# A change to a kernel

A Trainium2 kernel in raw Bass. Each change is traced through the code before it is run; then its result is given, and at the end why.

## The inputs

From the reference program:

~~~python
D_MODEL = 1024
BATCH = 1
SEQ = 256
DEPTH = 1
GRID_W = 64
CTX_LEN = 256
N_MIXERS = 2
N_HEADS = 16
HEAD_DIM = D_MODEL // N_HEADS
NA_MAX_ROWS = 8
NA_COLS = 16
POOL_SIZES = (2, 4, 8, 16)
N_POOL_GROUPS = len(POOL_SIZES)
POOL_GROUP_DIM = D_MODEL // N_POOL_GROUPS
N_EXPERTS = 32
TOP_K = 4
D_EXPERT = D_MODEL
SWIGLU_LIMIT = 7.0
SWIGLU_ALPHA = 1.702
RMS_EPS = 1e-6
N_ATTN_LAYERS = (DEPTH + N_MIXERS - 1) // N_MIXERS
N_POOL_LAYERS = DEPTH // N_MIXERS
kernel_name = 'hybrid_natten_pool_moe_dit'
_drawn_inputs = setup_inputs
def setup_inputs(seed: int = 0) -> dict:
    key = jax.random.key(seed)
    ks = jax.random.split(key, 20)
    f32 = jnp.float32
    D = D_MODEL
    nrm = lambda k, shape, s: jax.random.normal(k, shape, f32) * s
    return {
        'x': nrm(ks[0], (BATCH, SEQ, D), 1.0),
        'c': nrm(ks[1], (BATCH, D), 1.0),
        'ctx': nrm(ks[2], (BATCH, CTX_LEN, D), 1.0),
        'c_ctx': nrm(ks[3], (D,), 1.0),
        'ada_w': nrm(ks[4], (DEPTH, D, 6 * D), 0.5 * D ** -0.5),
        'ada_b': nrm(ks[5], (DEPTH, 6 * D), 0.02),
        'norm_g': 1.0 + nrm(ks[6], (DEPTH, 4, D), 0.05),
        'na_w_qkv': nrm(ks[7], (N_ATTN_LAYERS, D, 3 * D), D ** -0.5),
        'na_w_o': nrm(ks[8], (N_ATTN_LAYERS, D, D), D ** -0.5),
        'na_rpb': nrm(ks[9], (N_ATTN_LAYERS, N_HEADS, 2 * NA_MAX_ROWS - 1, 2 * NA_COLS - 1), 0.1),
        'pool_w': nrm(ks[10], (N_POOL_LAYERS, N_POOL_GROUPS, POOL_GROUP_DIM, POOL_GROUP_DIM), POOL_GROUP_DIM ** -0.5),
        'pool_b': nrm(ks[11], (N_POOL_LAYERS, N_POOL_GROUPS, POOL_GROUP_DIM), 0.02),
        'pool_scale': 1.0 + nrm(ks[12], (N_POOL_LAYERS, D), 0.1),
        'moe_w_router': nrm(ks[13], (DEPTH, D, N_EXPERTS), D ** -0.5),
        'moe_b_router': nrm(ks[14], (DEPTH, N_EXPERTS), 0.01),
        'moe_w_up': nrm(ks[15], (DEPTH, N_EXPERTS, D, 2 * D_EXPERT), D ** -0.5),
        'moe_b_up': nrm(ks[16], (DEPTH, N_EXPERTS, 2 * D_EXPERT), 0.02),
        'moe_w_down': nrm(ks[17], (DEPTH, N_EXPERTS, D_EXPERT, D), D_EXPERT ** -0.5),
        'moe_b_down': nrm(ks[18], (DEPTH, N_EXPERTS, D), 0.02),
    }
def setup_inputs(seed=0):
    import zlib
    import numpy as np
    out = dict(_drawn_inputs(seed))
    spreads = {}
    factors = {'na_rpb': 4.332, 'moe_b_up': 8.0, 'moe_b_down': 8.0, 'moe_b_router': 2.778}
    for name, (base, spread) in spreads.items():
        noise = np.random.default_rng([zlib.crc32(name.encode()), seed]).standard_normal(out[name].shape)
        drawn = base * np.exp(spread * noise) if base else spread * noise
        out[name] = __import__('jax').numpy.asarray(drawn.astype(out[name].dtype))
    for name, factor in factors.items():
        out[name] = (out[name] * factor).astype(out[name].dtype)
    return out
~~~

## The kernel

This version passes the check below. Parts that the changes do not touch are left out, as marked.

~~~python
from contextlib import ExitStack
import concourse.bass as bass
import numpy as np
from concourse import mybir
from concourse.alu_op_type import AluOpType as ALU
F32 = mybir.dt.float32
F32R = mybir.dt.float32r
BF16 = mybir.dt.bfloat16
I32 = mybir.dt.int32
ACT = mybir.ActivationFunctionType
AX = mybir.AxisListType
P = 128
D = 1024
TOK = 256
CTX = 256
KC = D // P
HEADS, HD = 16, 64
# ... lines 18 to 26 left out
SECOND = E - 1
# ... lines 28 to 30 left out
NCOL = FIXED + 1 + MAX_EXTRA + 1
# ... lines 32 to 35 left out
HALF = 512
RING = 12
ADA0, KK, VV, ADA1, WO = 0, 12, 16, 20, 28
EXP = ADA1 + 4
ADA2 = (32, 33, 34, 35, 36, 37, 38, 44)
SUMS = (20, 21, 22, 23, 32, 33, 24, 34, 25, 35, 26, 36, 27, 37, 38, 44)
QQ = (4, 7, 10, 11)
ADA0_CHUNKS = ((0, 1), (2, 3), (5, 6), (8, 9))
ADA0_FREED = (2, 4, 7, 10)
# ... lines 45 to 50 stand in the diff
          w_up, b_up, w_down, b_down, out):
    with ExitStack() as st:
        def sb(name, shape, dt=F32):
            return st.enter_context(nc.sbuf_tensor(name, shape, dt))
# ... lines 55 to 57 left out
        def sem(name):
            return st.enter_context(nc.semaphore(name))
        pair = [st.enter_context(nc.psum_tensor(f"pair{i}", [P, 2, HALF], F32)) for i in range(4)]
        bank = [pair[i // 2][:, i % 2, :] for i in range(8)]
        ring_low = also("ring_low", [P, RING, 2048])
        ring = sb("ring", [P, RING, 2048])
        kT_mem = sb("kT_mem", [P, KC * 512])
        tokens = sb("tokens", [P, 4, D])
        extra = sb("extra", [P, 3 * D])
# ... lines 67 to 77 left out
        q_mem = sb("q_mem", [P, KC * TOK])
# ... lines 79 to 81 left out
        v_mem = sb("v_mem", [P, 4 * D])
        v = v_mem[:, :].rearrange("p (t d) -> p t d", t=4)
        xT = v_mem[:, 0:512].rearrange("p (j s) -> p j s", j=4)
        glu = v_mem[:, 512:1024]
        lin = v_mem[:, 1024:1536]
        sig = v_mem[:, 1536:2048]
        act = v_mem[:, 2048:2560]
        aT = v_mem[:, 2560:3072].rearrange("p (j s) -> p j s", j=4)
        y_high, y_low = v_round[:, 3072:3584], hT_low_mem[:, 512:1024]
        combT = v_round[:, 3584:3840].rearrange("p (t s) -> p t s", t=2)
        comb_gates = v_mem[:, 3840:4096]
        wr2 = v_mem[:, 3072:3328].rearrange("p (k e) -> p k e", k=KC)
# ... lines 94 to 100 stand in the diff
        late_high = also("late_high", [P, 4 * D])
        late = sb("late", [P, 4 * D])
        for i in range(4):
            mod_high.append(also("mod_high", [P, D]) if i == 3 else late_high[:, D * i:D * i + D])
# ... lines 105 to 114 stand in the diff
        wtmp = extra[:, 0:2 * GRID_W].rearrange("p (i c) -> p i c", i=2)
        grow = pT_mem[0:2 * KC, 640:768]
# ... lines 117 to 121 left out
        w_high = [pT_high[:, :], gain_high]
        ident = sb("ident", [P, P])
        ones = sb("ones", [P, P])
        before = sb("before", [P, P])
# ... lines 126 to 131 left out
        gcol = sb("gcol", [P, 2 * KC])
        ada_rows = sb("ada_rows", [2 * KC, P])
# ... lines 134 to 172 left out
        expert_in = [sem(f"expert_in{j}") for j in range(PER)]
        last_in, last_up_in = sem("last_in"), sem("last_up_in")
        ring_free = sem("ring_free")
        split_step, x_split, ctx_high, ctx_split = sem("split_step"), sem("x_split"), sem("ctx_high"), sem("ctx_split")
        w_split, split_used = sem("w_split"), sem("split_used")
        in_g0, gcol_ready, cols_ready = sem("in_g0"), sem("gcol_ready"), sem("cols_ready")
        rowsT_done, mod_dve, mod_act = sem("rowsT_done"), sem("mod_dve"), sem("mod_act")
# ... lines 180 to 185 stand in the diff
        consts = sem("consts")
        dve_step = sem("dve_step")
# ... lines 188 to 195 stand in the diff
        bias_ready, bias_used = sem("bias_ready"), sem("bias_used")
        s_done, max_ready, exp_ready = sem("s_done"), sem("max_ready"), sem("exp_ready")
# ... lines 198 to 200 left out
        in_rows, colsT_done, wr_ready, logit0_done, logit0_ready = sem("in_rows"), sem("colsT_done"), sem("wr_ready"), sem("logit0_done"), sem("logit0_ready")
# ... lines 202 to 224 left out
        def expert_chunk_here(eng, p, j):
            eng.wait_ge(expert_in[j], p * 16 + 16)
        def slot_of(n):
            return (n + 8) % RING
        def tiles(b):
            rows = HALF_SLOTS if isinstance(b, int) and b < FIXED and PLACE_OF[b] in HALVES else SLOTS
# ... lines 231 to 243 stand in the diff
            else:
                eng.wait_ge(proj_done, KC // 2 + i - 8 + 1 - (i - 8) // 8)
# ... lines 246 to 249 left out
        def step_columns(s):
            return slot_of(step_chunk(s)), slice(D * (s % 2), D * (s % 2) + D)
# ... lines 252 to 257 left out
        def sums_past(n):
            return SUMS.index(n) + 1
# ... lines 260 to 267 left out
        def wchunk(n):
            return ring[:, slot_of(n), :]
        def wpair(n, i):
            return ring[:, slot_of(n + i // 2), D * (i % 2):D * (i % 2) + D]
        def load_bias(eng, h):
            s = h % BIAS_SLOTS
            for half in range(2):
                first = (h * RPB_ROWS + 5 - half) * RPB_COLS + 15 - (GRID_W - 1)
                src = bass.AP(rpb.tensor, first, [[1, GRID_W], [RPB_COLS, BIAS_ROWS], [1, GRID_W]])
                dst = bias[64 * half:64 * half + 64, s, :]
                eng.dma_start(dst.rearrange("p (i c) -> p i c", i=BIAS_ROWS), src).then_inc(in_bias[s], 16)
# ... lines 279 to 281 left out
        LAST_BANKS = ((6, 7), (0, 1))
        carried_rows = pair[3][:, :, :].rearrange("p a n -> p (a n)")
# ... lines 284 to 290 stand in the diff
            ada_k = ada_w[0].rearrange("(k p) n -> k p n", p=P)
            qkv_2k = w_qkv[0].rearrange("(j k p) n -> j p k n", p=P, k=2)
            wo_2k = w_o[0].rearrange("(j k p) n -> j p k n", p=P, k=2)
            def source(n):
                if n in QQ:
                    return qkv_2k[QQ.index(n), :, :, 0:D]
                if n < ADA1:
                    what = 1 + (n - KK) // 4
                    return qkv_2k[(n - KK) % 4, :, :, D * what:D * what + D]
                if n < WO:
                    return ada_k[n - ADA1, :, 2048:4096]
# ... lines 302 to 304 left out
            def load_modulation(x, i):
                n = ADA0_CHUNKS[x][i]
                rows = ada_w[0].rearrange("(i k p) n -> i p k n", p=P, k=4)[i]
                for kind in range(2):
                    c0 = D * kind + TOK * x
                    sp.dma_start(wpair(n, kind).rearrange("p (k c) -> p k c", k=4), rows[:, :, c0:c0 + TOK]).then_inc(slot_in[n % RING], 16)
            def load(n):
                if n in ADA2:
                    chain = group_of(n - RING)
                    sp.wait_ge(sums_done, sums_past(chain[chain.index(n - RING) + 1]))
                elif n >= RING:
                    sp.wait_ge(ring_free, n - RING + 1)
# ... lines 317 to 320 left out
                sp.dma_start(dst, src).then_inc(slot_in[n % RING], 16)
            sp.dma_start(tokens[:, 0:2, :], token_rows(x)).then_inc(in_x, 16)
# ... lines 323 to 326 left out
            sp.dma_start(tokens[:, 2:4, :], token_rows(ctx_in)).then_inc(in_ctx, 16)
# ... lines 328 to 332 left out
            sp.wait_ge(tr_done, 8)
            for i, n in enumerate((32, 33, 24, 34, 25, 35, 44, 26, 36, 27, 37, 28, 38, 29, 30, 31)):
                load(n)
                if i < BIAS_SLOTS:
                    load_bias(sp, i)
            up_2k = w_up[0].rearrange("e (j p k) n -> e j p (k n)", p=P, k=2)
            down_4k = w_down[0].rearrange("e (j p k) n -> e j p (k n)", p=P, k=4)
            def load_chunk(e, j, p):
                src = (up_2k[bass.ds(e, 1), j] if j < UPS else down_4k[bass.ds(e, 1), j - UPS])
                sp.dma_start(expert_chunk(p, j), src.rearrange("a p n -> (a p) n")).then_inc(expert_in[j], 16)
            def load_expert(e, p, chunks=range(PER)):
                for j in chunks:
# ... lines 345 to 373 stand in the diff
                load_expert(sp.value_load(whose_i[0:1, b:b + 1], min_val=0, max_val=E - 1), p)
            last_block = number_of_blocks(sp)
            with sp.Fori(FIXED, last_block) as b:
                e = sp.value_load(whose_i[0:1, bass.ds(b, 1)], min_val=0, max_val=E - 1)
                for j in range(PER - 1):
                    sp.wait_ge(ring_free, b * PER + (EXP + PER * (FIXED_PLACES - FIXED - 1) + j + 1))
                    if j != UPS - 1:
                        load_chunk(e, j, FIXED_PLACES)
                        continue
                    for half, landed in enumerate((expert_in[j], last_up_in)):
                        n = slice(2 * D * half, 2 * D * half + 2 * D)
                        rows = up_2k[bass.ds(e, 1), j].rearrange("a p n -> (a p) n")
                        sp.dma_start(expert_chunk(FIXED_PLACES, j)[:, n], rows[:, n]).then_inc(landed, 16)
                sp.wait_ge(ring_free, b * PER + (EXP + PER * (FIXED_PLACES - FIXED - 1) + PER))
                for half, landed in enumerate((expert_in[PER - 1], last_in)):
                    n = slice(2 * D * half, 2 * D * half + 2 * D)
                    rows = down_4k[bass.ds(e, 1), 1].rearrange("a p n -> (a p) n")
                    sp.dma_start(expert_chunk(FIXED_PLACES, PER - 1)[:, n], rows[:, n]).then_inc(landed, 16)
            for t in range(2):
                for i in range(2):
                    h = slice(HALF * i, HALF * i + HALF)
                    sp.wait_ge(fin_ready, 2 * t + (i + 1))
                    sp.dma_start(out[0][P * t:P * t + P, h], tmp[:, t, h]).then_inc(out_done, 16)
            sp.wait_ge(out_done, 64)
        @block.gpsimd
        def _(pool):
            g = nc.gpsimd
            n = 0
            g.memset(ones[:, :], 1.0).then_inc(pool_step, 1)
# ... lines 403 to 426 left out
            for r in range(2):
                for kind in range(2):
                    at = r + 64 * kind
                    pool.dma_start(adab[at:at + 33:32, 0, :].rearrange("j (x n) -> j x n", x=4), b0[kind]).then_inc(in_adab, 16)
# ... lines 431 to 454 left out
            pool.dma_start(br[:, :], b_router[0:1, :].to_broadcast([P, E])).then_inc(in_router, 16)
            for j in range(4):
# ... lines 457 to 468 stand in the diff
                rows8 = bias[:, s, :].rearrange("p (i c) -> p i c", c=GRID_W)
                g.tensor_tensor(rows8, rows8, wmask[:, :].unsqueeze(1).to_broadcast([P, BIAS_ROWS, GRID_W]),
# ... lines 471 to 477 stand in the diff
                    pr = probs[2 * (m % 2) + j]
# ... lines 479 to 487 stand in the diff
            powers(7, 1)
        @block.scalar
        def _(sc):
# ... lines 491 to 493 left out
            sc.dma_start(grow[0:KC, :], norm_g[0][0:1, :].rearrange("a (k p) -> (a k) p", p=P)).then_inc(in_g0, 16)
            sc.dma_start(grow[KC:2 * KC, :], norm_g[0][2:3, :].rearrange("a (k p) -> (a k) p", p=P)).then_inc(in_g0, 16)
            def squares(t):
                s.activation(kT_mem[:, D * t:D * t + D], tokens[:, t, :], ACT.Square,
# ... lines 498 to 505 left out
            s.activation(gcol[:, :], bank[1][:, 2 * KC:4 * KC], ACT.Copy).then_inc(gcol_ready, 1)
            s.activation(condT[:, :, 0:2], bank[1][:, 0:2 * KC].rearrange("p (r k) -> p k r", r=2),
                         ACT.Copy).then_inc(cond_ready, 1)
            def take_tokens(i):
                sc.wait_ge(tr_done, i + 1)
                t, k0 = i // 2, 4 * (i % 2)
                s.activation(hT[:, k0:k0 + 4, P * t:P * t + P], bank[TR_BANK[i]][:, :].rearrange("p (k t) -> p k t", k=4),
                             ACT.Copy).then_inc(tr_act, 1)
# ... lines 514 to 523 left out
            s.activation(v_mem[:, :], ones[:, 0:1].to_broadcast([P, 4 * D]), ACT.Copy, scale=0.0).then_inc(v_zero, 1)
            sc.wait_ge(v_zero, 1)
            sc.dma_start(v_mem[0:1, :], ada_b[0][2 * D:6 * D].rearrange("(a n) -> a n", a=1)).then_inc(in_adab_rest, 16)
# ... lines 527 to 538 left out
            for b in range(0, KC // 2, 2):
                sc.wait_ge(proj_done, b + 1)
                s.activation(two_rows(b), backwards(q_bank(b)), ACT.Copy, scale=HD ** -0.5).then_inc(proj_act, 1)
            def round_weights(s_):
                chunk_here(sc, step_chunk(s_))
                sc.wait_ge(split_used, s_ - 1)
                slot, cols = step_columns(s_)
                s.activation(w_high[s_ % 2], ring[:, slot, cols], ACT.Copy).then_inc(w_rounded, 1)
            for s_ in range(KC + 2, 2 * KC + 1):
                round_weights(s_)
            for i in range(8, 24, 2):
# ... lines 550 to 552 left out
                proj_here(sc, i)
                if i < 16:
# ... lines 555 to 563 stand in the diff
                    sc.wait_ge(pT_done, m - 1)
                for j in range(2):
                    s.activation(probs[2 * (m % 2) + j], pair[m % 2][:, j, :], ACT.Exp, bias=nmax[:, m % 2, j:j + 1],
                                 accum_out=psum_p[:, m % 2, j:j + 1]).then_inc(exp_ready, 1)
            def take_probsT(m):
                sc.wait_ge(pT_done, m + 1)
                if m >= 2:
                    sc.wait_ge(o_done, m - 1)
# ... lines 572 to 592 stand in the diff
            def take_exp_gate(t):
                sc.wait_ge(exp_gate_in, t + 1)
                s.activation(small[:, 8 + t, :], small[:, t, :], ACT.Exp, bias=nmax[:, 0, t:t + 1]).then_inc(exp_gate, 1)
            def take_x1T(t, half):
                i = 2 * t + half
                sc.wait_ge(x1T_done, i + 1)
                s.activation(x1T[:, 4 * half:4 * half + 4, P * t:P * t + P], bank[i][:, :].rearrange("p (k t) -> p k t", k=4),
                             ACT.Copy).then_inc(x1T_ready, 1)
            def take_part_logit(t):
                sc.wait_ge(part_logit_done, t + 1)
# ... lines 603 to 611 stand in the diff
                for i in range(2):
                    if (t, i) != (1, 1):
                        sc.wait_ge(wo_done, 2 * t + i + 1)
                    else:
                        sc.wait_ge(ring_free, EXP)
                    s.activation(junk[:, HALF * i:HALF * i + HALF], bank[4 + 2 * t + i][:, :], ACT.Square,
# ... lines 618 to 630 left out
            def take_xe(b):
                sc.wait_ge(gather_done, b + 1)
                s.activation(xe, bank[3][:, :], ACT.Copy).then_inc(xe_ready, 1)
            def take_xT(b):
                sc.wait_ge(xeT_done, b + 1)
                s.activation(xT, bank[3][:, :].rearrange("p (j s) -> p j s", j=4), ACT.Copy).then_inc(xT_ready, 1)
            take_xe(0)
            sc.wait_ge(gT_done, 1)
            s.activation(gT, bank[7][0:E, 0:TOK], ACT.Copy).then_inc(gT_ready, 1)
            take_xT(0)
            sc.wait_ge(rT_done, 1)
            s.activation(rT, bank[7][0:E, 0:TOK], ACT.Copy).then_inc(rT_ready, 1)
            def block_step(b, is_first=False, xT_first=True):
# ... lines 644 to 647 left out
                s.activation(comb_gates, bank[4][:, 0:TOK], ACT.Copy, accum_out=gate_slot[:, :]).then_inc(slot_gates, 1)
# ... lines 649 to 652 left out
                s.activation(aT[:, 2:4, :], bank[4][:, 0:TOK].rearrange("p (j s) -> p j s", j=2),
                             ACT.Copy).then_inc(aT_act, 1)
# ... lines 655 to 660 left out
                s.activation(y_high, bank[2][:, :], ACT.Copy, scale=gate_slot[:, 0:1]).then_inc(y_ready, 1)
# ... lines 662 to 678 left out
        def _(ve):
            d = nc.vector
            steps = [0]
            def step(ins):
                ins.then_inc(dve_step, 1)
                steps[0] += 1
# ... lines 685 to 690 stand in the diff
            ve.wait_ge(consts, 9)
            def make_turns():
# ... lines 693 to 715 left out
            def mean_squares(k, src, cols):
                d.tensor_scalar(ms[:, k, 0:cols], src, 1.0 / D, EPS, ALU.mult, ALU.add).then_inc(ms_ready, 1)
# ... lines 718 to 725 left out
            def sum_rows(i):
# ... lines 727 to 730 left out
                if k == 0:
                    ve.wait_ge(in_adab_rest, 16)
                    at = 0 if n == ADA1 else 2 * D
                    so_far = v_mem[:, at:at + 2 * D]
                else:
                    ve.wait_ge(sums_done, sums_past(chain[k - 1]))
                    so_far = wchunk(chain[k - 1])
                d.scalar_tensor_tensor(wchunk(n), wchunk(n), condT[:, k, 0:1], so_far, ALU.mult, ALU.add).then_inc(sums_done, 1)
            def add_rows(x_):
                n = slice(P * x_, P * x_ + P)
                ve.wait_ge(ring_free, ADA0_FREED[x_])
                ve.wait_ge(in_adab, 64)
                d.tensor_tensor(adab[:, 0, n], bank[x_ % 2][:, n], adab[:, 0, n], ALU.add).then_inc(rows_ready, 1)
            def take_columns(x_):
# ... lines 745 to 747 left out
                ve.wait_ge(rowsT_done, x_ + 1)
# ... lines 749 to 769 left out
            def split_weights(s):
                if s % 2 == 0:
                    chunk_here(ve, step_chunk(s))
                if s >= 2:
                    ve.wait_ge(split_used, s - 1)
# ... lines 775 to 778 left out
                else:
                    ve.wait_ge(w_rounded, s - KC - 1)
# ... lines 781 to 785 left out
            def take_projections(what):
                for i in range(8 * what + 1, 8 * what + 8, 2):
# ... lines 788 to 790 left out
                    else:
                        d.tensor_copy(v[:, (i - 16) // 2, HALF:D], bank[i % 8][:, :]).then_inc(proj_dve, 1)
# ... lines 793 to 814 left out
            split_weights(5)
            norm_tokens(1)
# ... lines 817 to 822 stand in the diff
            modulate_even(1, range(0, KC, 2))
            high_ctx(0)
# ... lines 825 to 834 left out
            for k in range(1, KC):
                split_weights(16 + k)
# ... lines 837 to 847 stand in the diff
                if t == 0:
                    ve.wait_ge(bias_ready, 2 * p + 2)
                sl, b0 = pair[m % 2][:, :, 0:256], 2 * p % BIAS_SLOTS
                d.tensor_tensor(sl, sl, bias[:, b0:b0 + 2, 2 * GRID_W * (1 - t):2 * GRID_W * (1 - t) + 256], ALU.add).then_inc(bias_used, 1)
                ve.wait_ge(bias_used, m + 1)
# ... lines 853 to 863 left out
            for m in range(DUOS):
                scores(m)
                if m >= 1:
# ... lines 867 to 891 stand in the diff
            step(d.tensor_copy(bup_part, bup))
# ... lines 893 to 903 stand in the diff
                ve.wait_ge(logit_done, t + 1)
# ... lines 905 to 909 left out
                step(d.memset(top[:, t, TOPK:8], NOT_A_LOGIT))
# ... lines 911 to 917 stand in the diff
                    h = slice(HALF * i, HALF * i + HALF)
                    d.tensor_tensor(tmp[:, t, h], bank[4 + 2 * t + i][:, :], gate1[:, h], ALU.mult).then_inc(mx_used, 1)
# ... lines 920 to 942 left out
            def make_pick(ranks, b):
                for t in range(2):
                    ins = d.tensor_scalar(pick[:, t, :], slot_no[:, 0, :], ranks[:, t, bass.ds(b, 1)], None, ALU.is_equal)
                ins.then_inc(pick_ready, 1)
            def make_comb(ranks, gates, b):
                for t in range(2):
                    ins = d.tensor_scalar(comb[:, t, :, :], slot_no[:, :, :], ranks[:, t, bass.ds(b, 1)],
                                          gates[:, t, bass.ds(b, 1)], ALU.is_equal, ALU.mult)
                ins.then_inc(comb_ready, 1)
            def make_bsel(b):
                d.tensor_copy(bsel, owner3[:, bass.ds(b, 1)].to_broadcast([3 * E, SLOTS])).then_inc(bsel_ready, 1)
# ... lines 954 to 967 left out
            for i in range(3):
                ins = d.tensor_scalar(owner3[E * i:E * i + E, 0:1], pmod[E * i:E * i + E, 0:1], 0.0, None, ALU.is_equal)
# ... lines 970 to 1004 left out
            for i in range(1, 3):
                ins = d.tensor_copy(owner3[E * i:E * i + E, :], owner)
# ... lines 1007 to 1011 left out
            ins = d.tensor_copy(gate_col[:, :, :], bank[5][:, 2 * NCOL:4 * NCOL].rearrange("p (t b) -> p t b", t=2))
            ins.then_inc(tables_ready, 1)
            ve.wait_ge(tables_ready, 1)
            def add_part(t, b, is_first=False, banks=(6, 7)):
                ve.wait_ge(part_done, b * 4 + (2 * t + 2))
                for n in range(2):
                    dst = acc[:, t, HALF * n:HALF * n + HALF]
                    if is_first:
                        d.tensor_copy(dst, bank[banks[n]][:, :]).then_inc(acc_done, 1 + (4 if (t, n) == (0, 0) else 0))
                    else:
                        d.tensor_tensor(dst, dst, bank[banks[n]][:, :], ALU.add).then_inc(acc_done, 1)
# ... lines 1023 to 1054 left out
            def gate_rows(t):
# ... lines 1056 to 1060 left out
                d.tensor_tensor(tmp[:, t, :], rows, gate2[:, :], ALU.mult).then_inc(gated, 1)
# ... lines 1062 to 1079 left out
        def _(pe):
            mm, tr = nc.tensor.matmul, nc.tensor.transpose
# ... lines 1082 to 1099 left out
            def ada_block(x_, halves=range(2)):
                for i in halves:
                    n = ADA0_CHUNKS[x_][i]
                    chunk_here(pe, n)
                    for k in range(4 * i, 4 * i + 4):
                        for j in range(4):
                            c0 = D * (j // 2) + TOK * (k % 4) + P * (j % 2)
                            last = mm(bank[x_ % 2][32 * j:32 * j + 32, P * x_:P * x_ + P], condT[:, k, :],
                                      wchunk(n)[:, c0:c0 + P], start=k == 0, stop=k == KC - 1)
                    last.then_inc(ring_free, 1)
            def turn_columns(x_):
# ... lines 1111 to 1120 stand in the diff
            ada_block(0, (1,))
# ... lines 1122 to 1136 left out
            def query_step(k, tiles=range(KC)):
# ... lines 1138 to 1142 left out
                for i in tiles:
                    for part, (w, h) in parts:
                        last = mm(q_bank(i // 2)[:, TOK * (i % 2):TOK * (i % 2) + TOK], w[:, P * i:P * i + P], h[:, 0:TOK],
                                  start=False, stop=False)
                        if part == 0 and i == KC - 1 and k % 2 == 1:
                            last.then_inc(ring_free, 1)
                    if i == KC - 1:
                        last.then_inc(split_used, 1)
                    if k == KC - 1 and i % 2 == 1:
                        mm(q_bank(i // 2), zeros[:, 0:P], zeros[:, P:P + HALF], start=False, stop=True).then_inc(proj_done, 1)
# ... lines 1153 to 1171 left out
            for s in range(KC, 3 * KC):
                what, k = s // KC, s % KC
                parts = parts_of(s)
                for i in range(8):
# ... lines 1176 to 1180 left out
                    for part, (w, h) in parts:
# ... lines 1182 to 1188 left out
                        if part == 0 and i == 7 and k % 2 == 1:
                            last.then_inc(ring_free, 1)
                    if i == 7:
                        last.then_inc(split_used, 1)
# ... lines 1193 to 1211 left out
            def mix(m):
# ... lines 1213 to 1216 left out
                for kc in range(4):
                    for j in range(2):
                        h = 2 * p + j
                        last = mm(bank[6][HD * j:HD * j + HD, P * t:P * t + P], v[:, kc, HD * h:HD * h + HD],
# ... lines 1221 to 1226 left out
            for m in range(DUOS):
                if m >= 1:
# ... lines 1229 to 1251 stand in the diff
                        if t == 0 and i == 0 and k % 2 == 0:
                            chunk_here(pe, WO + k // 2)
                        if t == 1 and i == 1 and k == 0:
                            pe.wait_ge(wr_ready, 1)
                        last = mm(bank[4 + 2 * t + i][:, :], oT[:, k, P * t:P * t + P],
                                  wpair(WO, k)[:, HALF * i:HALF * i + HALF], start=k == 0, stop=k == KC - 1)
                        if t == 1 and i == 1 and k % 2 == 1:
                            last.then_inc(ring_free, 1)
                    if (t, i) != (1, 1):
                        last.then_inc(wo_done, 1)
# ... lines 1262 to 1268 stand in the diff
                if t == 1:
                    idle_products(bank[4], 2)
# ... lines 1271 to 1289 left out
                mm(bank[5 + 2 * t][:, 0:E], part_logit[:, t, :], ident4, start=True, stop=True).then_inc(logit_done, 1)
# ... lines 1291 to 1296 left out
            mm(bank[0][:, E:2 * E], before[:, :], mask[:, 1, :], start=False, stop=True).then_inc(rank_done, 1)
            idle_products(bank[4], 3)
            pe.wait_ge(h2_ready, 2)
            def gather(b, frees=False):
                parts, rows, cols = tiles(b)
                pe.wait_ge(pick_ready, b + 1)
                for t in range(2):
                    for n in range(parts):
                        last = mm(bank[3][rows * n:rows * n + rows, 0:cols], pick[:, t, 0:rows], h2[:, t, cols * n:cols * n + cols],
                                  start=t == 0, stop=t == 1)
                        if (t, n) == (0, 0) and frees:
                            last.then_inc(ring_free, 1)
# ... lines 1309 to 1331 left out
            mm(bank[6][0:E, 10:12], ones[0:E, 0:E], classes, start=True, stop=True).then_inc(heavy_counted, 1)
            def count_extra():
                pe.wait_ge(over_ready, 1)
                mm(bank[6][0:E, 12:13], before[0:E, 0:E], over, start=True, stop=True).then_inc(first_done, 1)
# ... lines 1336 to 1370 left out
            def block_step(b, p, is_first=False, is_again=False, is_last=True):
# ... lines 1372 to 1388 left out
                def add_bias(half):
                    for n in range(parts):
                        ins = mm(up_out(half, n), bsel[:, 0:rows], up_columns(bup_parts, half, n),
                                 start=not is_first, stop=False)
                        if (half, n) == (0, 0) and not (is_first or is_again):
                            ins.then_inc(ring_free, 1)
# ... lines 1395 to 1397 left out
                def up_chunk(j):
# ... lines 1399 to 1402 left out
                    if is_last:
                        last.then_inc(ring_free, 1)
# ... lines 1405 to 1463 left out
                for k in range(KC):
# ... lines 1465 to 1476 left out
                    if k == 3 and is_last:
                        last.then_inc(ring_free, 1)
# ... lines 1479 to 1513 left out
~~~

## The check

Each version is built for the chip and then run in the instruction-level simulator with its race detector on. The run must end, and the outputs must be finite and agree with the reference within bounds. A version can fail by a data race, a semaphore race, a deadlock, NaN or inf, wrong values, a read of memory that it has not written, or a refusal by the build. The simulator fills memory that was never written with NaN and refuses most reads of bytes that still belong to an earlier tile.

## Change 1, to the kernel above

~~~diff
--- before.py
+++ after.py
@@ -45,6 +45,7 @@
 Q_BANK = 4
 PER, UPS = 6, 4
 BUFS = 9
+RING_PAIR = {0: 6, 1: 8, 2: 4, 5: 10, 6: 0, 7: 2}
 BIAS_SLOTS, BIAS_ROWS = 10, 6
 SUMS_AT = 5
 def build(nc, x, c, ctx_in, c_ctx, ada_w, ada_b, norm_g, w_qkv, w_o, rpb, w_router, b_router,
@@ -94,7 +95,7 @@
         wr_shift = v_mem[:, 3328:3584].rearrange("p (k e) -> p k e", k=KC)
         part_logit = v_mem[:, 3584:3840].rearrange("p (t s) -> p t s", t=2)
         logit0, wr_sum, ident4 = v_mem[:, 3872:3904], v_mem[:, 3904:3936], v_mem[:, 3968:4000]
-        scale2_col, shift2_col = v_mem[:, 3936:3944], v_mem[:, 3944:3952]
+        shift2_col, scale2_col, cols2 = v_mem[:, 3936:3944], v_mem[:, 3944:3952], v_mem[:, 3936:3952]
         tmp = v_mem[:, 0:2048].rearrange("p (t d) -> p t d", t=2)
         junk = v_mem[:, 2048:3072]
         mod_high, mod = [], []
@@ -105,10 +106,12 @@
             mod.append(sb("mod", [P, D]) if i == 3 else late[:, D * i:D * i + D])
         gate1, shift2, scale2, gate2 = mod
         h_high = [m.rearrange("p (k t) -> p k t", k=2) for m in (mod_high[0], mod_high[1], mod_high[2], mod_high[3][:, :])]
-        probs_mem = mod[2], mod[3]
-        probs = [m[:, 512 * i:512 * i + 512] for m in probs_mem for i in range(2)]
-        gain_high, gain = late_high[:, 3 * D:4 * D], late[:, 3 * D:4 * D]
+        probs = [extra[:, 512 * i:512 * i + 512] for i in range(4)]
+        mod_rows = [extra[:, 2048 + HALF * g:2048 + HALF * g + HALF] for g in range(2)]
+        gain_high = late_high[:, 3 * D:4 * D]
         adab = sb("adab", [P, 2, HALF])
+        gain_rows = adab
+        one_more = sb("one_more", [P, 1])
         pT_high = also("pT_high", [P, 1024])
         pT_mem = sb("pT_mem", [P, 1024])
         probsT = hT_mem[:, 2048:4096].rearrange("p (u k t) -> p u k t", u=4, k=4)
@@ -180,6 +183,8 @@
         in_c, in_adab, in_x, in_ctx = sem("in_c"), sem("in_adab"), sem("in_x"), sem("in_ctx")
         in_adab_rest = sem("in_adab_rest")
         in_router, in_gain, in_res = sem("in_router"), sem("in_gain"), sem("in_res")
+        gain_ones, mod_rows_ready = sem("gain_ones"), sem("mod_rows_ready")
+        in_mod = [sem(f"in_mod{g}") for g in range(2)]
         in_bdown, in_bup, out_done = sem("in_bdown"), sem("in_bup"), sem("out_done")
         in_bias = [sem(f"in_bias{i}") for i in range(BIAS_SLOTS)]
         pool_step = sem("pool_step")
@@ -188,8 +193,7 @@
         adab_zero = sem("adab_zero")
         c_sig, c_silu, c_T, cond_ready = sem("c_sig"), sem("c_silu"), sem("c_T"), sem("cond_ready")
         rows_ready, bc_done = sem("rows_ready"), sem("bc_done")
-        sums_done, v_zero, w_rounded, scale_row = sem("sums_done"), sem("v_zero"), sem("w_rounded"), sem("scale_row")
-        bc_dve, bc_act = sem("bc_dve"), sem("bc_act")
+        sums_done, v_zero, w_rounded = sem("sums_done"), sem("v_zero"), sem("w_rounded")
         ssq_ready, ms_ready, rstd_ready = sem("ssq_ready"), sem("ms_ready"), sem("rstd_ready")
         mod_ready, tr_done, tr_act = sem("mod_ready"), sem("tr_done"), sem("tr_act")
         proj_done, proj_act, proj_dve = sem("proj_done"), sem("proj_act"), sem("proj_dve")
@@ -231,13 +235,13 @@
             return P // rows, rows, D * rows // P
         def expert_chunk(p, j):
             i = (PER * p + j) % BUFS
-            if i == 0:
+            if i == 3:
                 return kT_mem[:, :]
-            if i == 1:
+            if i == 4:
                 return tokens[:, :, :].rearrange("p a d -> p (a d)")
             if i == 8:
                 return late[:, :]
-            return ring[:, 2 * i - 4:2 * i - 2, :].rearrange("p s n -> p (s n)")
+            return ring[:, RING_PAIR[i]:RING_PAIR[i] + 2, :].rearrange("p s n -> p (s n)")
         def proj_here(eng, i):
             if i % 8 == 7:
                 eng.wait_ge(split_used, i + 1)
@@ -284,7 +288,7 @@
         TR_BANK = [4, 5, 6, 7, 0, 1, 0, 1]
         DUOS = HEADS
         MASK_AT = [5 + i for i in range(HEADS - BIAS_SLOTS)]
-        BC_AT = [1, 3, 5, 9]
+        BC_AT = [1, 3]
         block = st.enter_context(nc.Block())
         @block.sync
         def _(sp):
@@ -345,29 +349,48 @@
                     sp.wait_ge(ring_free, EXP + PER * p + j - BUFS + 1)
                     sp.wait_ge(expert_in[j], 16 * p)
                     load_chunk(e, j, p)
+            def spread(g):
+                sp.wait_ge(mod_rows_ready, g + 1)
+                for j in range(4):
+                    row = mod[2 * g + j // 2][:, HALF * (j % 2):HALF * (j % 2) + HALF]
+                    for q in range(4):
+                        sp.dma_start(row[32 * q:32 * q + 32, :], mod_rows[g][32 * j:32 * j + 32, :]).then_inc(in_mod[g], 16)
+                for j in range(2):
+                    at = 32 * j if g else 64 + 32 * j
+                    sp.dma_start(ada_rows[KC * g + 4 * j:KC * g + 4 * j + 4, :],
+                                 mod_rows[g][at:at + 1, :].rearrange("a (m p) -> a m p", p=P)).then_inc(in_rows, 16)
+            def rest_of_bias(h):
+                sp.wait_ge(bias_used, 2 * ((h - BIAS_SLOTS) // 2 + 1))
+                load_bias(sp, h)
             sp.wait_ge(sums_done, sums_past(36))
-            load_chunk(0, 5, 0)
+            load_chunk(0, 0, 0)
             sp.wait_ge(sums_done, sums_past(44))
             sp.dma_start(bup, b_up[0]).then_inc(in_bup, 16)
-            for h in range(BIAS_SLOTS, HEADS):
-                sp.wait_ge(bias_used, 2 * ((h - BIAS_SLOTS) // 2 + 1))
-                load_bias(sp, h)
+            load_chunk(0, 1, 0)
+            rest_of_bias(10)
+            rest_of_bias(11)
+            spread(0)
+            rest_of_bias(12)
+            rest_of_bias(13)
+            sp.wait_ge(bc_done, 2)
+            load_chunk(0, 2, 0)
+            rest_of_bias(14)
+            rest_of_bias(15)
+            spread(1)
             sp.wait_ge(s_done, DUOS)
-            load_chunk(0, 0, 0)
+            load_chunk(0, 3, 0)
             sp.wait_ge(bias_used, DUOS)
-            load_chunk(0, 1, 0)
-            sp.wait_ge(bc_done, 8)
             load_chunk(0, 4, 0)
-            sp.wait_ge(expert_in[0], 16)
-            load_chunk(SECOND, 0, 1)
             sp.wait_ge(bup_split, 1)
-            sp.wait_ge(expert_in[1], 16)
-            load_chunk(SECOND, 1, 1)
-            for j in range(2, 4):
-                sp.wait_ge(ring_free, ADA1 + 2 * (j - 2) + 2)
-                load_chunk(0, j, 0)
+            load_chunk(0, 5, 0)
+            for j in range(2):
+                sp.wait_ge(ring_free, ADA1 + 2 * j + 2)
+                sp.wait_ge(expert_in[j], 16)
+                load_chunk(SECOND, j, 1)
             sp.wait_ge(h2_ready, 2)
-            load_expert(SECOND, 1, range(2, PER))
+            sp.wait_ge(expert_in[2], 16)
+            load_chunk(SECOND, 2, 1)
+            load_expert(SECOND, 1, range(3, PER))
             sp.wait_ge(tables_ready, 1)
             for p in range(2, FIXED_PLACES):
                 b = PLACE_OF.index(p)
@@ -457,12 +480,11 @@
                 pool.wait_ge(ctx_high, j + 1)
                 g.tensor_tensor(hT_low[:, 2 * j:2 * j + 2, TOK:2 * TOK], hT[:, 2 * j:2 * j + 2, TOK:2 * TOK],
                                 h_high[j][:, :, TOK:2 * TOK], ALU.subtract).then_inc(ctx_split, 1)
-            def gain_row(i):
-                if i == 1:
-                    pool.wait_ge(split_used, 24)
-                else:
-                    pool.wait_ge(bc_dve, 2 * i - 2)
-                pool.dma_start(gain, norm_g[0][i:i + 1, :].to_broadcast([P, D])).then_inc(in_gain, 16)
+            pool.wait_ge(rowsT_done, 4)
+            for g_, j, i in ((0, 0, 1), (0, 1, 1), (1, 0, 2), (1, 1, 2), (1, 2, 3), (1, 3, 3)):
+                h = slice(HALF * (j % 2), HALF * (j % 2) + HALF)
+                pool.dma_start(gain_rows[32 * j:32 * j + 32, g_, :],
+                               norm_g[0][i:i + 1, h].to_broadcast([32, HALF])).then_inc(in_gain, 16)
             def mask_bias(h):
                 s = h % BIAS_SLOTS
                 pool.wait_ge(in_bias[s], 32 * (h // BIAS_SLOTS + 1))
@@ -471,7 +493,6 @@
                                 ALU.add).then_inc(bias_ready, 1)
             for h in range(BIAS_SLOTS):
                 mask_bias(h)
-            gain_row(1)
             for m in range(DUOS):
                 pool.wait_ge(sum_inv, m + 1)
                 for j in range(2):
@@ -479,9 +500,6 @@
                     g.tensor_scalar(pr, pr, rinv[:, m % 2, j:j + 1], 1.0, ALU.mult, ALU.mult).then_inc(prob_ready, 1)
                 if m in MASK_AT:
                     mask_bias(BIAS_SLOTS + MASK_AT.index(m))
-                if m == BC_AT[3] + 1:
-                    gain_row(2)
-            gain_row(3)
             for k in range(2, 6):
                 powers(k, 1)
             powers(6, 1)
@@ -555,9 +573,6 @@
                     s.activation(kT[:, i - 8, :], bank[i % 8][:, :], ACT.Copy).then_inc(proj_act, 1)
                 else:
                     s.activation(v[:, (i - 16) // 2, 0:HALF], bank[i % 8][:, :], ACT.Copy).then_inc(proj_act, 1)
-            def take_shift2(i):
-                sc.wait_ge(bc_done, 2 + i + 1)
-                s.activation(shift2[:, HALF * i:HALF * i + HALF], bank[7][:, :], ACT.Copy).then_inc(bc_act, 1)
             def softmax_exp(m):
                 sc.wait_ge(max_ready, m + 1)
                 if m >= 2:
@@ -572,21 +587,8 @@
                 a = 2 * (m % 2)
                 s.activation(probsT[:, a:a + 2, :, :].rearrange("p u k t -> p (u k t)"),
                              pair[2][:, :, :].rearrange("p u c -> p (u c)"), ACT.Copy).then_inc(pT_ready, 1)
-            def turn_shift2(j):
-                sc.wait_ge(bc_act, j + 1)
-                sc.dma_start(ada_rows[4 * j:4 * j + 4, :],
-                             shift2[0:1, HALF * j:HALF * j + HALF].rearrange("a (m p) -> a m p", p=P)).then_inc(in_rows, 16)
-            def turn_scale2(j):
-                row = q_mem[0:1, HALF * j:HALF * j + HALF]
-                sc.wait_ge(bc_dve, 3 + j)
-                s.activation(row, bank[j][0:1, :], ACT.Copy).then_inc(scale_row, 1)
-                sc.wait_ge(scale_row, j + 1)
-                sc.dma_start(ada_rows[KC + 4 * j:KC + 4 * j + 4, :], row.rearrange("a (m p) -> a m p", p=P)).then_inc(in_rows, 16)
             for m in range(DUOS):
                 softmax_exp(m)
-                if m - 2 in BC_AT[2:]:
-                    take_shift2(BC_AT.index(m - 2) - 2)
-                    turn_shift2(BC_AT.index(m - 2) - 2)
                 if m >= 1:
                     take_probsT(m - 1)
             take_probsT(DUOS - 1)
@@ -603,9 +605,10 @@
                 s.activation(part_logit[:, t, :], bank[4 + 2 * t][:, 0:P], ACT.Copy).then_inc(part_logit_ready, 1)
             sc.wait_ge(s_done, DUOS)
             sc.dma_start(x1, token_rows(x)).then_inc(in_res, 16)
+            for g_ in range(2):
+                sc.wait_ge(in_mod[g_], 256)
+            sc.wait_ge(in_rows, 64)
             sc.dma_start(bdown, b_down[0]).then_inc(in_bdown, 16)
-            turn_scale2(0)
-            turn_scale2(1)
             for t in range(2):
                 if t == 1:
                     sc.wait_ge(ssq_ready, 7)
@@ -685,6 +688,8 @@
                 ve.wait_ge(dve_step, steps[0])
             d.memset(adab[:, :, :], 0.0).then_inc(adab_zero, 1)
             d.memset(condT[:, :, :], 0.0).then_inc(cond_ready, 1)
+            d.memset(one_more[0:64, :], 1.0)
+            d.memset(one_more[64:128, :], 0.0)
             ve.wait_ge(c_sig, 1)
             d.tensor_tensor(csig, csig, crow, ALU.mult).then_inc(c_silu, 1)
             ve.wait_ge(pool_step, 2)
@@ -817,6 +822,7 @@
             split_weights(6)
             add_rows(3)
             take_columns(3)
+            d.memset(gain_rows[64:128, 0, :], 1.0).then_inc(gain_ones, 1)
             modulate_block(3)
             split_weights(7)
             ve.wait_ge(tr_act, 8)
@@ -837,11 +843,17 @@
                 sum_rows(KC + k - 1)
             sum_rows(2 * KC - 1)
             take_projections(2)
-            def make_gate1(i):
-                ve.wait_ge(in_gain, 16)
-                ve.wait_ge(bc_done, i + 1)
-                h = slice(HALF * i, HALF * i + HALF)
-                d.tensor_tensor(gate1[:, h], bank[7][:, :], gain[:, h], ALU.mult).then_inc(bc_dve, 1)
+            def make_mod_rows(g):
+                if g == 0:
+                    ve.wait_ge(in_gain, 96)
+                    ve.wait_ge(gain_ones, 1)
+                ve.wait_ge(bc_done, g + 1)
+                if g == 0:
+                    ins = d.tensor_tensor(mod_rows[0], bank[7][:, :], gain_rows[:, 0, :], ALU.mult)
+                else:
+                    ins = d.scalar_tensor_tensor(mod_rows[1], bank[7][:, :], one_more[:, 0:1], gain_rows[:, 1, :],
+                                                 ALU.add, ALU.mult)
+                ins.then_inc(mod_rows_ready, 1)
             def scores(m):
                 p, t = m // 2, m % 2
                 ve.wait_ge(s_done, m + 1)
@@ -867,25 +879,19 @@
                     invert(m - 1)
                 if m >= 5 and m % 2 == 1:
                     take_o((m - 5) // 2)
-                if m - 2 in BC_AT[:2]:
-                    make_gate1(BC_AT.index(m - 2))
+                if m - 1 in BC_AT:
+                    make_mod_rows(BC_AT.index(m - 1))
             invert(DUOS - 1)
             take_o(HEADS // 2 - 2)
             take_o(HEADS // 2 - 1)
             def scale_router():
                 ve.wait_ge(in_router, 32)
                 ve.wait_ge(colsT_done, 1)
-                d.tensor_copy(shift2_col, bank[7][:, 0:KC])
-                step(d.scalar_tensor_tensor(scale2_col, bank[7][:, KC:2 * KC], 1.0, gcol[:, KC:2 * KC], ALU.add, ALU.mult))
+                step(d.tensor_copy(cols2, bank[7][:, 0:2 * KC]))
                 d.tensor_tensor(wr2, wr[:, :, :], scale2_col.unsqueeze(2).to_broadcast([P, KC, E]), ALU.mult).then_inc(wr_ready, 1)
                 step(d.tensor_tensor(wr_shift, wr[:, :, :], shift2_col.unsqueeze(2).to_broadcast([P, KC, E]), ALU.mult))
                 d.tensor_scalar(ident4, slot_no[:, 0, 0:E], pmod[:, 0:1], 1.0, ALU.subtract, ALU.is_equal)
                 d.tensor_reduce(wr_sum, wr_shift.rearrange("p k e -> p e k"), AX.X, ALU.add).then_inc(wr_ready, 1)
-            ve.wait_ge(in_gain, 32)
-            for i in range(2):
-                ve.wait_ge(bc_done, 4 + i + 1)
-                h = slice(HALF * i, HALF * i + HALF)
-                d.scalar_tensor_tensor(scale2[:, h], bank[i][:, :], 1.0, gain[:, h], ALU.add, ALU.mult).then_inc(bc_dve, 1)
             ve.wait_ge(in_bup, 16)
             step(d.tensor_copy(bup_parts[0:E, :], bup))
             step(d.tensor_tensor(bup, bup, bup_parts[0:E, :], ALU.subtract))
@@ -893,11 +899,6 @@
             step(d.tensor_tensor(bup, bup, bup_part, ALU.subtract))
             d.tensor_copy(bup_parts[E:2 * E, :], bup_part)
             d.tensor_copy(bup_parts[2 * E:3 * E, :], bup).then_inc(bup_split, 1)
-            ve.wait_ge(in_gain, 48)
-            for i in range(2):
-                ve.wait_ge(bc_done, 6 + i + 1)
-                h = slice(HALF * i, HALF * i + HALF)
-                d.tensor_tensor(gate2[:, h], bank[2 + i][:, :], gain[:, h], ALU.mult).then_inc(bc_dve, 1)
             scale_router()
             logit, top, rest, gate_e, mask = (small[:, 2 * i:2 * i + 2, :] for i in (0, 1, 3, 4, 5))
             def choose(t):
@@ -911,7 +912,8 @@
                 step(d.match_replace(rest[:, t, :], top[:, t, 0:8], logit[:, t, :], NOT_A_LOGIT))
                 d.tensor_tensor(mask[:, t, :], rest[:, t, :], logit[:, t, :], ALU.not_equal).then_inc(mask_ready, 1)
             ve.wait_ge(in_res, 16)
-            ve.wait_ge(bc_dve, 6)
+            ve.wait_ge(in_mod[0], 256)
+            ve.wait_ge(in_mod[1], 256)
             for t in range(2):
                 for i in range(2):
                     ve.wait_ge(ssq_ready, 5 + 3 * t + i)
@@ -1111,10 +1113,11 @@
                 pe.wait_ge(rows_ready, x_ + 1)
                 n = slice(P * x_, P * x_ + P)
                 tr(bank[2 + x_ % 2][:, n], adab[:, 0, n], ident[:, :]).then_inc(rowsT_done, 1)
-            def broadcast(n, jobs, banks):
-                for i, b in zip(jobs, banks):
-                    mm(bank[b][:, :], ones[:, :], wchunk(n)[:, HALF * i:HALF * i + HALF],
-                       start=True, stop=True).then_inc(bc_done, 1)
+            def sum_partitions(n):
+                for j in range(4):
+                    last = mm(bank[7][32 * j:32 * j + 32, :], ones[:, 0:32], wchunk(n)[:, HALF * j:HALF * j + HALF],
+                              start=True, stop=True)
+                last.then_inc(bc_done, 1)
             ada_block(0, (0,))
             for i in range(2):
                 transpose_tokens(i)
@@ -1229,23 +1232,20 @@
                     transpose_probs(m - 1)
                 if m + 2 < DUOS:
                     score(m + 2)
-                if m in BC_AT:
-                    i = BC_AT.index(m)
-                    if i == 0:
-                        pe.wait_ge(sums_done, sums_past(ADA1 + KC - 1))
-                    elif i < 3:
-                        pe.wait_ge(bc_dve, i)
-                    else:
-                        pe.wait_ge(bc_act, 1)
-                    broadcast(ADA1 + KC - 1, [i], [7])
+                if m == BC_AT[0]:
+                    pe.wait_ge(sums_done, sums_past(ADA1 + KC - 1))
+                    sum_partitions(ADA1 + KC - 1)
+                if m == BC_AT[1]:
+                    pe.wait_ge(sums_done, sums_past(ADA2[KC - 1]))
+                    pe.wait_ge(mod_rows_ready, 1)
+                    sum_partitions(ADA2[KC - 1])
                 if m >= 2:
                     mix(m - 2)
             transpose_probs(DUOS - 1)
             mix(DUOS - 2)
             mix(DUOS - 1)
-            pe.wait_ge(sums_done, sums_past(ADA2[KC - 1]))
-            broadcast(ADA2[KC - 1], range(4), range(4))
             pe.wait_ge(o_ready, HEADS // 2)
+            pe.wait_ge(mod_rows_ready, 2)
             for t in range(2):
                 for i in range(2):
                     for k in range(KC):
@@ -1262,7 +1262,6 @@
                     if (t, i) == (0, 1):
                         pe.wait_ge(in_rows, 64)
                         tr(bank[7][:, 0:2 * KC], ada_rows[:, :], ident[0:2 * KC, 0:2 * KC]).then_inc(colsT_done, 1)
-            pe.wait_ge(bc_dve, 6)
             pe.wait_ge(wr_ready, 2)
             mm(bank[3][:, 0:E], ones[:, :], wr_sum, start=True, stop=True).then_inc(logit0_done, 1)
             for t in range(2):
~~~

### Trace

1. Hunks in order.
- `RING_PAIR` added.
- `scale2_col`/`shift2_col` swap, and `cols2` spans `v_mem` 3936:3952.
- `probs` moves to `extra` 0:2048, `mod_rows` takes `extra` 2048:3072, `gain_rows` is `adab`, `one_more` is new.
- Semaphores: `gain_ones`, `mod_rows_ready`, two `in_mod` in; `scale_row`, `bc_dve`, `bc_act` out.
- `expert_chunk` remapped; `BC_AT` is two entries.
- SP: `spread`, reordered chunk and bias loads.
- Pool: six gain DMAs replace `gain_row`.
- ACT: shift2/scale2 work removed; waits added before `bdown`.
- DVE: `one_more` and ones memsets, `make_mod_rows`, shorter `scale_router`, `in_mod` waits.
- PE: `sum_partitions` replaces `broadcast`; several `bc_dve` waits go.

2. Do the four quarters carry the right values? Chunk 27 holds columns 2048:4096, so j=0,1 is gate1 and j=2,3 is shift2; chunk 44 gives scale2 and gate2. `mm(bank[7][32 * j:32 * j + 32, :], ones[:, 0:32], ...)` leaves one column sum on each of 32 partitions. The output is 512 fp32, one bank, at starts 0/32/64/96, each in its own quadrant. Only the last matmul increments `bc_done`; the Trainium skill's TensorE page states that matmuls complete in program order.

3. Gains. For g=0, partitions 0:64 hold norm 1 and 64:128 hold 1.0, giving gate1*g1 and shift2. For g=1, `one_more` is 1 below 64 and 0 above: (scale2+1)*g2 and gate2*g3. Six DMAs give 96, which is the wait. Both formulas match the removed code.

4. Is `adab` free when refilled? Pool waits `rowsT_done` 4, all four transposes. The DVE memset of `gain_rows[64:128, 0, :]` follows `take_columns(3)`, which waits `rowsT_done` x_+1 = 4. The DMA writes 0:64 of that half, so the two are disjoint. Half 1 was zeroed at DVE start; `rows_ready` comes from later DVE instructions, so that write is ordered too. The printed lines read only `adab[:, 0, n]`. Whether an unseen line reads half 1 is not shown.

5. `make_mod_rows` operands: one PSUM input, with SBUF inputs and output all starting at partition 0. One PSUM tensor input is legal for VectorE. `one_more` is written long before m=4, with waits on later DVE work between, so its same-engine read has an ordering chain.

6. `spread` counts. Four j times four q is 16 DMAs, 256 on `in_mod[g]`. Destinations for g=0: j=0 to mod[0] columns 0:512, j=3 to mod[1] 512:1024; all four 32-row groups are filled. Row DMAs: g=0 reads partitions 64 and 96 (shift2) into `ada_rows` 0:8; g=1 reads 0 and 32 (scale2) into 8:16. Total `in_rows` is 64, only ever waited in full. The transpose puts shift2 in columns 0:8 and scale2 in 8:16, in `cols2` order. The gain is already in scale2, so dropping `gcol` there is right.

7. Does `spread` overwrite live `late`? `mod_high` was read by K/V projections. `mod_rows_ready` 1 follows `bc_done` 1, a PE instruction after them. `probs` no longer occupies mod[2], mod[3], so `spread(1)` has no reader to disturb. DVE waits both `in_mod` at 256 before gate1 and later uses.

8. Is `extra` safe? `wtmp` feeds the Pool mask work preceding `bias_ready`, which DVE waits on before `max_ready` and the first exp. `bdown` now waits `in_mod` and `in_rows`, which protects `mod_rows` if it shares columns 2048:3072. If `x1` lies in 0:2048, its DMA follows `take_probsT(DUOS - 1)`, which waits `pT_done` 16, so every `probs` reader is finished. Any other early tenant would stand in the lines left out.

9. Ring map. Slots by `slot_of`: 27 in 11, 28..31 in 0..3, 33 in 5, 34..38 in 6..10, 44 in 4.
- Chunk 0 takes 6,7 after the sum of 36, which is the last reader of 35.
- Chunk 1 takes 8,9 after the sum of 44; 36 and 37 were read by the sums of 37 and 38.
- Chunk 2 takes 4,5 after `bc_done` 2, the reader of 44.
- Chunks 3 and 4 take kT and tokens after `s_done` and `bias_used` 16, the waits those memories had before.
- Chunk 5 takes 10,11: 38 and 27 are read. The wait on `bup_split` that formerly guarded slots 10,11 now precedes this load.
- Second expert j=0,1 take slots 0..3 after `ring_free` 22 and 24, the frees of WO pairs.
- j=2 is index 8, `late`, after `h2_ready` 2 and `expert_in[2]` 16.
- j=3 is index 0, waiting `ring_free` EXP+1, first chunk released. A later one, p=2 j=0, is index 3 and waits EXP+4.

10. Deadlock? SP: bias 10, 11 need `bias_used` 2; `spread(0)` needs `mod_rows_ready` 1. PE at m=1 does transposes of m=0, score 3, then the sum; DVE at m=2 multiplies. PE at m=3 waits `mod_rows_ready` 1, already due; DVE at m=4 waits `bc_done` 2. SP then loads chunk 2 and bias 14, 15, which Pool masks at m=9, 10 and DVE needs at p=7, m=14. Bias 12, 13 need `bias_used` 4, masked at m=7, 8. Bias 10 is masked at m=5, used at m=10. No cycle. ACT's wait on `in_mod[1]` depends only on SP, DVE and PE work already ahead.

11. Removed PE waits. Does bank 7 get reused too early? The second sum waits `mod_rows_ready` 1; the column transpose and the output projection follow `mod_rows_ready` 2. Projection (1,1) into bank 7 waits `wr_ready` 1, after `cols2` was copied. Bank 3 for `logit0_done` formerly waited `bc_dve` 6 because of broadcasts to banks 0..3; those broadcasts are gone. Its last scores were read by exp 15, whose result PE transposed already. The first sum on bank 7 follows the projections as the removed broadcast did at the same m=1.

12. Space and names. SBUF growth is one [P,1] tensor, semaphores grow by one net. `gain`, `bc_dve` and `bc_act` have no printed use left.

13. No fault follows from the printed lines. The riskiest new access is the DMA spread from `mod_rows` into `late`, closed by `mod_rows_ready` on the source, PE order behind `bc_done` on the destination, and `in_mod` 256 at the reader. The residual risk is a hidden tenant of `extra` or `adab` half 1. The forecast is a pass.

Verdict before the run: it passes the check (chance of passing: 82 in 100).

### Result

The version passed the check. It also gave the right result on a Trainium2 chip.

## Why change 1 passed

A near version failed with a data race:

~~~text
RaceCondition: Serialization hazard (Pool instruction with Q7 core 4 writing SBUF partitions 64-79 then Pool instruction with Q7 core 0 writing SBUF partitions 64-79): the earlier instruction is Pool instruction #38 and engine Pool is only synchronized with Pool instructions through #32 when the current instruction issues; two Q7 cores both reading, or both writing, the same 16 SBUF partitions at the same time can corrupt data and hang the Pool engine (seen on trn2 hardware). Make the Pool engine wait for the earlier instruction's completion before it issues the current one.
Earlier instruction:
[cut]
~~~

From that version to this one:

~~~diff
--- before.py
+++ after.py
@@ -482,5 +482,4 @@
                                 h_high[j][:, :, TOK:2 * TOK], ALU.subtract).then_inc(ctx_split, 1)
             pool.wait_ge(rowsT_done, 4)
-            g.memset(gain_rows[64:128, 0, :], 1.0).then_inc(gain_ones, 1)
             for g_, j, i in ((0, 0, 1), (0, 1, 1), (1, 0, 2), (1, 1, 2), (1, 2, 3), (1, 3, 3)):
                 h = slice(HALF * (j % 2), HALF * (j % 2) + HALF)
@@ -824,4 +823,5 @@
             add_rows(3)
             take_columns(3)
+            d.memset(gain_rows[64:128, 0, :], 1.0).then_inc(gain_ones, 1)
             modulate_block(3)
             split_weights(7)
~~~

The easy place to break is the constant 1.0 that `make_mod_rows(0)` needs on partitions 64 to 127 of `gain_rows[:, 0, :]`. Here the Vector engine writes it, after `take_columns(3)` has waited for `rowsT_done` to reach 4, so the last transpose has read `adab`. The increment of `gain_ones` is waited on before the multiply. The Pool DMAs write partitions 0 to 63 of that half, so they do not meet the memset.

In the near version Pool did the same memset. Its operand starts at partition 64, so core 0 writes partitions 64 to 79. In a Pool instruction over all 128 partitions, core 4 writes those partitions. The message names exactly this pair of cores; its cut text does not name the operands. The earlier instruction is likely the last `g.tensor_tensor(hT_low[...])` of the context split. `pool.wait_ge(rowsT_done, 4)` waits on the Tensor engine, and the message says Pool was synchronized with itself only through #32, not #38.

The deciding rule, two Q7 cores on the same 16 partitions without a wait for completion, comes from the message. The GPSIMD page adds that consecutive Pool instructions are no barrier between cores. Moving the memset to `d.memset` takes the shifted operand off Pool. The near version on a chip: not run.

The trace in hindsight. The forecast was right. One sentence in step 10 is false: ACT's wait on `in_mod[1]` does not depend only on SP, DVE and PE work. It also depends on Pool, because `make_mod_rows(0)` waits for `in_gain` to reach 96 from the Pool DMAs, and the `bias_used` counts ahead of `spread(1)` need Pool's `bias_ready`. Those Pool DMAs, and the first ten `mask_bias` calls whose `bias_ready` these counts need, stand before Pool's loop over `m`, so this adds no cycle. Step 4 came nearest to the deciding place: it tied the Vector memset to `rowsT_done` 4 and found its partitions disjoint from the DMAs. It did not say why that memset must not stand on Pool without a wait for the completion of the earlier Pool instructions: there a start at 64 changes which core serves which partitions. Steps 9 to 11 close the ring, the bias loads and bank 7 with counts that recompute. Step 4 on the second half of `adab`, and steps 7 and 8 on earlier tenants of `late` and `extra`, rest partly on left-out lines. The simulator pass shows no race there on its run, and the chip run gave the right result.

To carry over. When a change adds a Pool compute instruction whose operand starts above partition 0, count the Q7 cores from that start and look for a wait on the completion of the preceding Pool instructions that cover the same partitions with other cores. A wait on another engine's semaphore need not give that order.
